# A change to a kernel

A Trainium2 kernel in Tile. Each change is traced through the code before it is run; then its result is given, and at the end why.

## The inputs

From the reference program:

~~~python
D_MODEL = 1024
BATCH = 1
SEQ = 256
DEPTH = 1
SSD_EXPAND = 2
SSD_D_INNER = SSD_EXPAND * D_MODEL
SSD_HEAD_DIM = 64
SSD_HEADS = SSD_D_INNER // SSD_HEAD_DIM
SSD_GROUPS = 4
SSD_HEADS_PER_GROUP = SSD_HEADS // SSD_GROUPS
SSD_STATE = 128
SSD_CONV = 4
SSD_CHUNK = 128
SSD_CONV_CH = SSD_D_INNER + 2 * SSD_GROUPS * SSD_STATE
SSD_DT_MIN = 0.001
SSD_DT_MAX = 0.1
DA_HEAD_DIM = 64
DA_HEADS = D_MODEL // (2 * DA_HEAD_DIM)
DA_V_DIM = 2 * DA_HEAD_DIM
DA_WIDTH = DA_HEADS * 2 * DA_HEAD_DIM
Q_BLOCK = 128
N_BRANCH = 2
D_FF = 2816
EPS = 1e-6
IN_SIZES = [SSD_D_INNER, SSD_CONV_CH, SSD_HEADS, DA_WIDTH, DA_WIDTH, DA_WIDTH, N_BRANCH * D_MODEL]
D_IN_PROJ = sum(IN_SIZES)
IN_SPLITS = np.cumsum(IN_SIZES)[:-1].tolist()
kernel_name = "hybrid_ssd_diffattn_macaron_block"
~~~

The reference program's inputs, by name, type and shape:

~~~text
x: float32 [1, 256, 1024]
ffn1_pre_g: float32 [1, 1024]
ffn1_w_gate: float32 [1, 1024, 2816]
ffn1_w_up: float32 [1, 1024, 2816]
ffn1_w_down: float32 [1, 2816, 1024]
ffn1_post_g: float32 [1, 1024]
mix_pre_g: float32 [1, 1024]
w_in: float32 [1, 1024, 10272]
gate_b: float32 [1, 2048]
ssd_conv_w: float32 [1, 4, 3072]
ssd_conv_b: float32 [1, 3072]
ssd_dt_bias: float32 [1, 32]
ssd_A_log: float32 [1, 32]
ssd_D: float32 [1, 32]
ssd_norm_g: float32 [1, 2048]
ssd_w_branch: float32 [1, 2048, 1024]
da_lambda_q1: float32 [1, 64]
da_lambda_k1: float32 [1, 64]
da_lambda_q2: float32 [1, 64]
da_lambda_k2: float32 [1, 64]
da_subln_g: float32 [1, 128]
da_w_branch: float32 [1, 1024, 1024]
w_out: float32 [1, 1024, 1024]
mix_post_g: float32 [1, 1024]
ffn2_pre_g: float32 [1, 1024]
ffn2_w_gate: float32 [1, 1024, 2816]
ffn2_w_up: float32 [1, 1024, 2816]
ffn2_w_down: float32 [1, 2816, 1024]
ffn2_post_g: float32 [1, 1024]
~~~

## The kernel

This version passes the check below. Parts that the changes do not touch are left out, as marked.

~~~python
from contextlib import ExitStack
import concourse.bass as bass
import concourse.tile as tile
from concourse import mybir
from concourse._compat import with_exitstack
F32 = mybir.dt.float32
F32R = mybir.dt.float32r
AF = mybir.ActivationFunctionType
ALU = mybir.AluOpType
AX = mybir.AxisListType
SILU = "silu_and_others"
EXP_LN = "natural_log_exp_and_others"
SIGMOID = "sigmoid_and_others"
P = 128
T = 256
D = 1024
FF = 2816
KD = D // P
EPS = 1e-6
H_SSD = 32
H_ATT = 8
NEG = -1e30
K4_BUFS = 29
K3_BUFS = 4
K2_BUFS = 7
RAW_BUFS = 3
H_PAD, ACS_PAD = 32, 0
AHEAD = 3
WARM = 5
FILL = 2
TAIL = 3
BG_US = 3.15
QK_US = 2.4
GATE_US = 1.75
SSD_US = 1.55
DOWN = {"f1": "q1 p q2 p q3 ppp", "f2": "q1 p q2 p q3 ppp"}
FIRST, LAST = (1, 2, 3, 5, 7, 6, 4), (1, 6, 7, 2, 5, 3, 4)
BREAK, STOP = object(), object()
@with_exitstack
def tile_hybrid_layer(ctx: ExitStack, tc: tile.TileContext, x, ffn1_pre_g, ffn1_w_gate, ffn1_w_up,
                      ffn1_w_down, ffn1_post_g, mix_pre_g, w_in, gate_b, ssd_conv_w, ssd_conv_b,
                      ssd_dt_bias, ssd_A_log, ssd_D, ssd_norm_g, ssd_w_branch, da_lambda_q1,
                      da_lambda_k1, da_lambda_q2, da_lambda_k2, da_subln_g, da_w_branch, w_out,
                      mix_post_g, ffn2_pre_g, ffn2_w_gate, ffn2_w_up, ffn2_w_down, ffn2_post_g, out):
    nc = tc.nc
    const = ctx.enter_context(tc.tile_pool(name="const", bufs=1))
    sb = ctx.enter_context(tc.tile_pool(name="sb", bufs=1))
    ps = ctx.enter_context(tc.tile_pool(name="ps", bufs=1, space=bass.MemoryType.PSUM))
    dram = ctx.enter_context(tc.tile_pool(name="dram", bufs=1, space=bass.MemoryType.DRAM))
    def k4(shape, name, dt=F32):
        return sb.tile(shape, dt, tag="k4", name=name, bufs=K4_BUFS)
    def k3(shape, name, dt=F32):
        return sb.tile(shape, dt, tag="k3", name=name, bufs=K3_BUFS)
    def k2(shape, name, dt=F32):
        return sb.tile(shape, dt, tag="k2", name=name, bufs=K2_BUFS)
    def jk(shape, name):
        return sb.tile(shape, F32, tag="jk", name=name, bufs=2)
    def tiny(n, name):
        return sb.tile([P, n], F32, tag=f"tiny{n}", name=name, bufs=16 if n <= 2 else 10)
    def pj(name):
        return ps.tile([P, 512], F32, tag="pj", name=name, bufs=3)
    def pjt(name):
        return pj(name).rearrange("p (m t) -> p m t", m=2)
    def bg(shape, name):
        return ps.tile(shape, F32, tag="bg", name=name, bufs=5)
    class Quad:
        PLAIN = {1: 0, 5: 1, 2: 2, 3: 3}
        def __init__(self, i, w, k0, products):
            self.i, self.w, self.k0, self.sums, self.products = i, w, k0, {}, products
            self.uses = [[p for p in products if p in (1, 6)], [5], [p for p in products if p in (2, 4)], [3]]
        def quarter(self, n, p):
            self.uses[n].remove(p)
            return raws[self.i + n // 2][:, :, (n % 2) * 512:(n % 2 + 1) * 512]
        def of_dram(self, k, c):
            return self.w[self.k0 + k * T:self.k0 + (k + 1) * T, c * 512:(c + 1) * 512].rearrange(
                "(j p) c -> p j c", p=P)
        def added(self):
            nc.gpsimd.dma_start(raws[self.i][:, :, 512:], self.of_dram(0, 0), accum_op=ALU.add)
            t = self.sums[7] = k4([P, 2, 512], f"wt{self.i}7")
            nc.sync.dma_start(t, self.of_dram(0, 1))
            nc.gpsimd.dma_start(t, self.of_dram(1, 1), accum_op=ALU.add)
        def give_back(self):
            for j in range(2):
                if raws[self.i + j] is not None and not self.uses[2 * j] and not self.uses[2 * j + 1]:
                    raws[self.i + j] = None
                    load_to(self.i + j + 1 + RAW_BUFS)
        def sum_of(self, p):
            if p not in self.sums:
                n, m = {6: (0, 7), 4: (2, 6)}[p]
                m = self.sum_of(m)
                t = k4([P, 2, 512], f"wt{self.i}{p}")
                nc.vector.tensor_tensor(t, self.quarter(n, p), m, ALU.add)
                self.sums[p] = t
            return self.sums[p]
        def split(self, p):
            load_to(self.i + 2)
            hi = k4([P, 2, 512], f"wqh{self.i}{p}", F32R)
            src = self.quarter(self.PLAIN[p], p) if p in self.PLAIN else self.sum_of(p)
            nc.scalar.copy(hi, src)
            for later in self.products[self.products.index(p) + 1:][:1]:
                if later in (4, 6):
                    self.sum_of(later)
            lo = k4([P, 2, 512], f"wql{self.i}{p}", F32R)
            nc.vector.tensor_sub(lo, src, hi.bitcast(F32))
            self.give_back()
            return lambda kt: hi[:, kt, :], lambda kt: lo[:, kt, :]
    chunks, units, quads = [], [], {}
    def chunk(src, shape):
        units.append((len(chunks), None))
        chunks.append((src, shape))
    def t_chunk(w, k0, c0):
        chunk(w[k0:k0 + D, c0:c0 + T].rearrange("(j p) c -> p j c", p=P), [P, KD, T])
    def s_chunk(w, k0, c0):
        chunk(w[k0:k0 + 512, c0:c0 + 512].rearrange("(j p) c -> p j c", p=P), [P, 4, 512])
    def n_chunk(w, k0):
        chunk(w[k0:k0 + 2 * P, :].rearrange("(j p) c -> p j c", p=P), [P, 2, D])
    def quad(w, k0, products):
        n = len(units)
        for k in (k0, k0 + 2 * P):
            n_chunk(w, k)
        del units[n:]
        q = quads[len(chunks) - 2] = Quad(len(chunks) - 2, w, k0, products)
        units.extend((q, p) for p in products)
    down, QUADS = {}, {}
    for tag, plan in DOWN.items():
        QUADS[tag] = [int(c) for c in plan if c.isdigit()]
        rest = [j for j in range(FF // T) if j // 2 not in QUADS[tag]]
# ... lines 128 to 135 left out
    def ffn_chunks(tag, wg, wu, wd):
        for w in (wg, wu):
            for k0 in (0, 512):
                s_chunk(w[0], k0, 0)
        for j in range(2, FF // T):
            t_chunk(wg[0], 0, j * T)
            t_chunk(wu[0], 0, j * T)
        for kind, j in down[tag]:
            if kind == "q":
                quad(wd[0], j * 2 * T, LAST if j == QUADS[tag][-1] else FIRST)
            else:
                n_chunk(wd[0], j * T)
    ffn_chunks("f1", ffn1_w_gate, ffn1_w_up, ffn1_w_down)
    for c in range(2):
        for k0 in (0, 512):
# ... lines 151 to 169 left out
    for c in range(4):
        n_chunk(w_out[0], c * 2 * P)
    ffn_chunks("f2", ffn2_w_gate, ffn2_w_up, ffn2_w_down)
    raws, splits = [], []
    normed = {"lo": None, "cast": None}
    last_wlo = [None]
    def behind(m, what):
        if normed[what] is not None:
            tc.add_manual_dep(m.ins, normed[what].name, order, reason="behind a norm")
        return m
    taken = [0]
    def load_to(n):
        while len(raws) < min(n, len(chunks)):
            i = len(raws)
            src, shape = chunks[i]
            r = sb.tile(shape, F32, tag="raw", name=f"raw{i}", bufs=RAW_BUFS)
            nj = shape[1] // 4 if i == 0 else shape[1] // 2 if i < 4 else shape[1]
            for j in range(0, shape[1], nj):
                nc.sync.dma_start(r[:, j:j + nj, :], src[:, j:j + nj, :])
            raws.append(r)
            if i in quads:
                quads[i].added()
    def split_steps(ahead=True):
        i, _ = units[len(splits)]
        load_to(i + 1)
# ... lines 195 to 216 left out
    def split_to(n):
        while len(splits) < min(n, len(units)):
            of, p = units[len(splits)]
            if p is not None:
                splits.append(of.split(p))
                continue
            for _ in split_steps():
                pass
    def ahead_of(i, n):
        n *= 4
        while n > 0 and i < len(units):
            n -= 4 if units[i][1] is None else 1
            i += 1
        return i
    def take(ahead=AHEAD):
        i = taken[0]
        taken[0] += 1
        split_to(ahead_of(i, ahead))
        (of, p), w = units[i], splits[i]
        splits[i] = None
        if p is not None:
            return w
        his, los = w
        nj = chunks[of][1][1] // 2
        return (lambda j: his[j // nj][:, j % nj, :], lambda j: los[j // nj][:, j % nj, :])
    def split(hi, lo, src):
        nc.scalar.copy(hi, src)
        nc.vector.tensor_sub(lo, src, hi.bitcast(F32))
    def mm_t(acc, w, act, k0=0, first=True, last=True, ks=range(KD)):
        (wh, wl), (ah, al, _) = w, act
        acc = acc if isinstance(acc, list) else [acc[:, m, :] for m in range(2)]
        for m in range(2):
            cs = slice(m * P, (m + 1) * P)
            for j in ks:
                nc.tensor.matmul(acc[m], wh(j)[:, cs], ah(k0 + j), start=first and j == ks[0], stop=False)
                nc.tensor.matmul(acc[m], wh(j)[:, cs], al(k0 + j), start=False, stop=False)
            for j in ks:
                nc.tensor.matmul(acc[m], wl(j)[:, cs], ah(k0 + j), start=False, stop=last and j == ks[-1])
    def mm_w(dst, name, w, act, scale=None):
        (wh, wl), (ah, _, ahl) = w, act
        for m in range(2):
            acc = pj(f"{name}{m}")
            cs = slice(m * P, (m + 1) * P)
            for j in range(KD):
                if j:
                    nc.tensor.matmul(acc[:, :T], wl(j)[:, cs], ah(j), start=False, stop=False)
                nc.tensor.matmul(acc, wh(j)[:, cs], ahl(j), start=j == 0, stop=j == KD - 1)
                if not j:
                    nc.tensor.matmul(acc[:, :T], wl(j)[:, cs], ah(j), start=False, stop=False)
            if scale is None:
                nc.scalar.copy(dst[:, m, :], acc[:, T:])
                nc.vector.tensor_tensor(dst[:, m, :], acc[:, :T], dst[:, m, :], ALU.add)
# ... lines 269 to 271 left out
    def mm_nat(acc, w, act, k0, first, last, late):
        (wh, wl), (ah, al) = w, act
        pairs = [(ah, wh), (al, wh), (ah, wl)] if late == "w" else [(ah, wh), (ah, wl), (al, wh)]
        terms = [(p, j) for j in range(4) for p in pairs[:2]] if late == "w" else \
            [(p, j) for p in pairs[:2] for j in range(4)]
        terms += [(pairs[2], j) for j in range(4)]
        for i, ((a, b), j) in enumerate(terms):
            nc.tensor.matmul(acc, a(k0 + j), b(j), start=first and i == 0, stop=last and i == 11)
    def mm_both(accs, w, acts, k0, first, last, between={}):
        wh, wl = w
        his = [[(b, a, wh, j) for b in range(2) for a in acts[b]] for j in range(4)]
        los = [[(b, acts[b][0], wl, j) for b in range(2)] for j in range(4)]
        terms = his[0] + his[1] + los[0] + his[2] + los[1] + his[3] + los[2] + los[3]
        for i, (b, x_, w_, j) in enumerate(terms):
            nc.tensor.matmul(accs[b], x_(k0 + j), w_(j), start=first and j == 0 and w_ is wh and x_ is acts[b][0],
                             stop=last and j == 3 and w_ is wl)
            if i + 1 in between:
                between[i + 1]()
    act_since, act_fence, act_last, unit_done = [], [None], [None], {}
    order = mybir.DependencyInfo(mybir.DependencyClass.NoSync, mybir.DependencyReason.DATA)
    def act_table(name):
        f = nc.scalar.preload_act_table_set(name)
        for prev in act_since:
            tc.add_manual_dep(f.ins, prev, order, reason="activation table")
        act_since.clear()
        act_fence[0] = f.ins.name
    def act(*args, **kw):
        a = nc.scalar.activation(*args, **kw)
        if act_fence[0] is not None:
            tc.add_manual_dep(a.ins, act_fence[0], order, reason="activation table")
        act_since.append(a.ins.name)
        act_last[0] = a.ins
    order_of, ordered = [ExitStack()], [False]
    def own_order(*engines):
        if not ordered[0]:
            order_of[0].enter_context(tc.manual_schedule(engines=set(engines)))
            ordered[0] = True
    def free_order():
        order_of[0].close()
        ordered[0] = False
    PE, ACT, DVE, SP = (e.engine for e in (nc.tensor, nc.scalar, nc.vector, nc.sync))
    own_order(PE, ACT, DVE, SP)
    stage_a = const.tile([P, P], F32, name="stage_a")
    stage_b = const.tile([P, P], F32, name="stage_b")
    stage_f = const.tile([KD, P + H_PAD], F32, name="stage_f")[:, :P]
    nc.scalar.dma_start(stage_f, ffn1_pre_g[0].rearrange("(c p) -> c p", p=P))
    h = const.tile([P, 2, D], F32, name="h")
# ... lines 319 to 325 left out
    zeros = const.tile([P, P], F32, name="zeros")
    nc.vector.memset(zeros, 0.0)
    ident = const.tile([P, P], F32, name="ident")
# ... lines 329 to 331 left out
    small = const.tile([P, 2], F32, name="small")
# ... lines 333 to 335 left out
    ones = const.tile([P, P], F32, name="ones")
    nc.gpsimd.memset(ones, 1.0)
    pw = pj("warm")[:, :P]
    def warm(n):
        for i in range(n):
            nc.tensor.matmul(pw, zeros, zeros, start=True, stop=True)
    warm(WARM)
    cols_f = const.tile([P, KD], F32, name="cols_f")
# ... lines 344 to 346 left out
    cols_a = const.tile([P, P], F32, name="cols_a")
    col, gain_rows = {}, []
    row = 0
    for name, v in (("mx", mix_pre_g), ("f2", ffn2_pre_g),
                    ("ng", ssd_norm_g), ("cb", ssd_conv_b), ("sg", da_subln_g)):
        n = v.shape[1] // P
# ... lines 353 to 357 left out
    def new_u(tag):
        for i in range(2):
            uT[i] = sb.tile([P, 4, 2, T], F32R, tag="u8", name=f"u{i}_{tag}", bufs=2)
    act_u = (lambda j: uT[j // 4][:, j % 4, 0, :], lambda j: uT[j // 4][:, j % 4, 1, :],
             lambda j: uT[j // 4][:, j % 4, :, :])
    uh, ul, _ = act_u
    def sum_sq(ss, src, fold, name):
        junk = jk([P, 512], name)[:, :src.shape[1]]
        nc.scalar.activation(junk, src, AF.Square, scale=(fold / D) ** 0.5, accum_out=ss)
    def rstd_of(ss, fold, name):
        r = tiny(1, name)
        nc.gpsimd.tensor_scalar(r, ss[:, 0:1], ss[:, 1:2], fold * EPS, ALU.add, ALU.add)
        f = nc.gpsimd.tensor_tensor(r, r, nhalf, ALU.pow)
        last_pool[0] = f.ins
        return r
    last_pool, last_unit = [None], [None]
    def transposed(b, q, src, name):
        pu = bg([P, 4, P], f"pu_{name}{b}{q}")
        for i in range(4):
            nc.tensor.transpose(pu[:, i, :], src[:, i * P:(i + 1) * P], ident)
        return pu
    def gained(pu, q, g, hi, lo):
        for i in range(4):
            nc.scalar.activation(hi[:, i, :], pu[:, i, :], AF.Identity, scale=g(q * 4 + i))
        for i in range(4):
            nc.vector.scalar_tensor_tensor(lo[:, i, :], pu[:, i, :], g(q * 4 + i), hi[:, i, :].bitcast(F32),
                                           ALU.mult, ALU.subtract)
    def turn(b, q, src, g, to, name):
        pu = transposed(b, q, src, name)
        gained(pu, q, g, *to(q))
        return pu
    def in_u(b):
        bs = slice(b * P, (b + 1) * P)
        return lambda q: (uT[q][:, :, 0, bs], uT[q][:, :, 1, bs])
    def of_block(to):
        parts = [to(q) for q in range(2)]
        return lambda j: parts[j // 4][0][:, j % 4, :], lambda j: parts[j // 4][1][:, j % 4, :]
    def square(ss, b, q, tag, eng=None):
        src = h[:, b, halves[q]]
        if eng is nc.vector:
            nc.vector.scalar_tensor_tensor(jk([P, 512], f"sq_{tag}{b}{q}"), src, 1.0 / D, src, ALU.mult,
                                           ALU.mult, accum_out=ss[:, q:q + 1])
        else:
            sum_sq(ss[:, q:q + 1], src, 1.0, f"sq_{tag}{b}{q}")
    def rms(b, tag):
        ss = tiny(2, f"ss_{tag}{b}")
        for q in range(2):
            square(ss, b, q, tag)
        return rstd_of(ss, 1.0, f"r_{tag}{b}")
    def unit(b, q, r, tag, eng):
        un = k2([P, 512], f"un_{tag}{b}{q}")
        last_unit[0] = eng.tensor_scalar(un, h[:, b, halves[q]], r, None, ALU.mult).ins
        return un
    def diag(r, tag):
        dr = k2([P, P], f"dr_{tag}")
        last_pool[0] = nc.gpsimd.tensor_scalar(dr, ident, r, None, ALU.mult).ins
        return dr
    def on_rows(rb, dr, tag):
        nc.tensor.matmul(rb, ones, dr, start=True, stop=True)
        rbs = k2([P, P], f"rbs_{tag}")
        nc.scalar.copy(rbs, rb)
        return rbs
    def rescaled(pus, rbs, g, tag):
        out = []
        for q in range(2):
            us = k2([P, 4, P], f"us_{tag}{q}")
            for i in range(4):
                nc.vector.scalar_tensor_tensor(us[:, i, :], pus[q][:, i, :], g(q * 4 + i), rbs, ALU.mult,
                                               ALU.mult)
            out.append(us)
        return out
    def set_u(b, us):
        for q in range(2):
            split(*in_u(b)(q), us[q])
    def norm_half(n, b, q, acc, pg, fold, tag, cs=slice(0, 512)):
        if q == 0:
            n["ss"] = tiny(2, f"sp_{tag}{b}")
        sum_sq(n["ss"][:, q:q + 1], acc[:, cs], fold, f"jp_{tag}{b}{q}")
        if q == 0 and fold > 1.0:
            n["e"] = tiny(1, f"ep_{tag}{b}")
            nc.vector.tensor_scalar(n["e"], n["ss"][:, 0:1], fold * EPS, None, ALU.add)
        if ("og", q) not in n:
            n["og", q] = k2([P, 512], f"og_{tag}{b}{q}")
        n["mul"] = nc.vector.tensor_tensor(n["og", q][:, cs], acc[:, cs], pg[:, halves[q]][:, cs], ALU.mult).ins
    def norm_quarter(n, b, q, acc, pg, fold, tag, cs, after):
        ss, e = tiny(1, f"sq_{tag}{b}"), tiny(1, f"eq_{tag}{b}")
        sum_sq(ss, acc[:, cs], fold, f"jq_{tag}{b}{q}")
        n["og", q] = k2([P, 512], f"og_{tag}{b}{q}")
        m = nc.vector.tensor_tensor(n["og", q][:, cs], acc[:, cs], pg[:, halves[q]][:, cs], ALU.mult)
        tc.add_manual_dep(m.ins, after.ins.name, order, reason="behind the last products")
        nc.vector.tensor_scalar(e, ss, n["e"], None, ALU.add)
        n["e"] = e
    def rstd_act(ss, e, name):
        r = tiny(1, name)
        act(r, ss[:, 1:2], AF.Ln, bias=e)
        act(r, r, AF.Exp, scale=-0.5)
        return r
    def norm_end(n, b, fold, tag):
        if fold > 1.0:
            r = rstd_act(n["ss"], n["e"], f"rp_{tag}{b}")
            n["exp"] = act_last[0]
        else:
            r = rstd_of(n["ss"], fold, f"rp_{tag}{b}")
        for q in range(2):
            hq = h[:, b, halves[q]]
            n["h"] = nc.vector.scalar_tensor_tensor(hq, n["og", q], r, hq, ALU.mult, ALU.add).ins
    def load_gain(v, name):
        pg = k4([P, D], name)
        nc.gpsimd.dma_start(pg, v[0].partition_broadcast(P))
        return pg
    def mm_n(acc, acts, ready, turned, begun=lambda: None, pairs=None, begin=True, taken_all=lambda: None, norms=None,
             half=lambda b, q: None, quarters=(), tail=None):
        pairs = pairs or range(len(acts) // 2)
        n = len(pairs)
        held = []
        def one(i, w, parts, late=True, others=True, cs=slice(0, 512), to=None):
            wh, wl = w
            for kt in range(2):
                ah, al = acts[2 * pairs[i] + kt]
                for b, qs in parts:
                    ts = slice(b * P, (b + 1) * P)
                    for x_, w_ in ((ah, wh), (al, wh), (ah, wl)):
                        if not (late if kt == 1 and w_ is wl else others):
                            continue
                        for q in qs:
                            nc.tensor.matmul(acc[b][q][:, cs] if to is None else to, x_[:, ts],
                                             w_(kt)[:, halves[q]][:, cs],
                                             start=to is not None and kt == 0 and x_ is ah and w_ is wh or
                                             begin and i == 0 and kt == 0 and x_ is ah and w_ is wh,
                                             stop=i == n - 1 and kt == 1 and w_ is wl)
                if i == 0:
                    begun()
        for i in range(n):
            w = take(min(n - i, AHEAD))
            if i < n - TAIL:
                one(i, w, ((0, (0, 1)), (1, (0, 1))))
            else:
                held.append((i, w))
        taken_all()
        own_order(PE)
        for q in range(2):
            for i, w in held:
                one(i, w, ((0, (q,)),), late=not norms or q == 1 or i < n - 1)
                if norms and q == 1 and i == n - TAIL:
                    one(*held[-1], ((0, (0,)),), others=False)
                    half(0, 0)
            if not norms or q == 1:
                half(0, q)
        ready(0)
        split_to(ahead_of(taken[0], AHEAD - 2))
        if norms:
            normed["lo"] = norms[0]["h"]
        split_to(ahead_of(taken[0], AHEAD - 1))
        for q in range(2):
            for i, w in held:
                if q == 1 and i == n - TAIL:
                    turned()
                if quarters and q == 1 and i == n - 1:
                    for cs, to in zip(quarters, (None, tail)):
                        one(i, w, ((1, (q,)),), cs=cs, to=to)
                else:
                    one(i, w, ((1, (q,)),))
            half(1, q)
        if not norms:
            split_to(ahead_of(taken[0], AHEAD))
        ready(1)
        if norms:
            if len(splits) < len(units):
                steps = split_steps()
                normed["lo"] = norms[1]["mul"]
                next(steps)
                normed.update(lo=norms[1]["h"], cast=norms[1]["exp"])
                for _ in steps:
                    pass
            normed.update(unit_done)
    def sums_of(g, even, odd):
        bs = (slice(0, P), slice(P, T))
        v = k4([P, 4, 2, P], f"sv{g}")
        hi, lo = ((k3 if g < 3 else k4)([P, 3, 2, P], f"s{n}{g}", F32R) for n in "hl")
        more = k2([P, 2, 2, P], f"s4{g}", F32R)
        nc.vector.tensor_sub(v[:, 0], even[:, :, bs[1]], odd[:, :, bs[1]])
        nc.vector.tensor_sub(v[:, 2], even[:, :, bs[0]], even[:, :, bs[1]])
        nc.vector.tensor_sub(v[:, 1], v[:, 0], even[:, :, bs[0]])
        nc.vector.tensor_tensor(v[:, 3], odd[:, :, bs[0]], v[:, 1], ALU.add)
        split(hi, lo, v[:, 0:3])
        split(more[:, 0], more[:, 1], v[:, 3])
        return ([hi[:, i] for i in range(3)] + [more[:, 0]], [lo[:, i] for i in range(3)] + [more[:, 1]])
    def mm_quads(acts, sums, tag):
        bank = {p: bg([P, 512], f"acc_{tag}p{p}") for p in (2, 3, 5, 4, 8)}
        bank.update({p: pj(f"acc_{tag}p{p}") for p in (1, 6, 7)})
        acc = [[bank[2], bank[3]], [bank[4], bank[8]]]
        begun, n_quads = set(), max(n for n, (kind, j) in enumerate(down[tag]) if kind == "q") + 1
        of_quads = down[tag][:n_quads]
        def mm(p, x_, w_, last):
            nc.tensor.matmul(bank[p], x_, w_, start=p not in begun, stop=last and p in (1, 5, 6, 7))
            begun.add(p)
        for n, (kind, j) in enumerate(of_quads):
            last = n == n_quads - 1
            if kind == "p":
                wh, wl = take()
                for kt in range(2):
                    ah, al = acts[2 * j + kt]
                    for b in range(2):
                        ts = slice(b * P, (b + 1) * P)
                        for x_, w_ in ((ah, wh), (al, wh), (ah, wl)):
                            for q in range(2):
                                p = ((2, 3), (4, 8))[b][q]
                                mm(p, x_[:, ts], w_(kt)[:, halves[q]], False)
                continue
            sh, sl = sums[j]
            for p in LAST if last else FIRST:
                wh, wl = take()
                for kt in range(2):
                    if p in (1, 2, 4):
                        k, b = {1: (0, 0), 2: (2, 0), 4: (2, 1)}[p]
                        ah, al = (x_[:, b * P:(b + 1) * P] for x_ in acts[4 * j + k + kt])
                    else:
                        ah, al = (x_[{5: 0, 6: 1, 7: 2, 3: 3}[p]][:, kt, :] for x_ in (sh, sl))
                    for x_, w_ in ((ah, wh), (al, wh), (ah, wl)):
                        mm(p, x_, w_(kt), last and kt == 1 and w_ is wl)
            sums[j] = None
        p1, u2, u3, u4, c4 = (k2([P, 512], f"{n}_{tag}") for n in ("p1", "u2", "u3", "u4", "c4"))
        add = lambda o, a, b: nc.vector.tensor_tensor(o, a, b, ALU.add)
        def combine():
            nc.scalar.copy(p1, bank[1])
            m = add(u2, bank[6], p1)
            tc.add_manual_dep(m.ins, last_wlo[0].name, order, reason="behind the last chunk's weights")
            add(u3, bank[7], u2)
            nc.vector.tensor_sub(u4, bank[5], u2)
            nc.vector.tensor_sub(c4, bank[5], u3)
        return acc, [[p1, u4], [u3, c4]], combine, [j for kind, j in down[tag][n_quads:]]
    class Norm:
        def __init__(self, tag, g):
            self.tag, self.g, self.pus = tag, g, []
            new_u(tag)
            self.to0 = in_u(0)
            self.left = []
        def block0(self):
            for q in range(2):
                self.turn0(q)
            self.r0 = rms(0, self.tag)
        def turn0(self, q):
            self.pus.append(turn(0, q, h[:, 0, halves[q]], self.g, self.to0, self.tag))
        def unit1(self, scalar):
            if scalar:
                ss, e = tiny(2, f"ss_{self.tag}1"), tiny(1, f"e_{self.tag}1")
                square(ss, 1, 0, self.tag)
                nc.scalar.activation(e, ss[:, 0:1], AF.Identity, bias=eps_c)
                square(ss, 1, 1, self.tag)
                r = rstd_act(ss, e, f"r_{self.tag}1")
                unit_done["cast"] = act_last[0]
            else:
                r = rms(1, self.tag)
            self.un = [unit(1, q, r, self.tag, nc.vector) for q in range(2)]
            unit_done["lo"] = last_unit[0]
        def turn1(self, q):
            turn(1, q, self.un[q], self.g, in_u(1), self.tag)
        def products(self, evict, at):
# ... lines 616 to 618 left out
            for b in range(2):
                act = of_block(self.to0 if b == 0 else in_u(1))
                for i in range(2):
# ... lines 622 to 626 left out
                            f()
                    if b == 1:
                        evict(b, i, acc, None)
                    else:
                        self.left.append(lambda i=i, acc=acc: evict(0, i, acc, self.r0))
            free_order()
        def turns1(self):
            for q in range(2):
                self.turn1(q)
        def settle(self):
            for f in self.left:
                f()
            self.left.clear()
        def rescale(self):
            rbs = on_rows(bg([P, P], f"rb_{self.tag}"), diag(self.r0, self.tag), self.tag)
            set_u(0, rescaled(self.pus, rbs, self.g, self.tag))
    ov = out[0].rearrange("(b p) d -> p b d", p=P)
    def store(b):
        for q, eng in enumerate((nc.sync, nc.scalar)):
            eng.dma_start(ov[:, b, halves[q]], h[:, b, halves[q]])
    def ffn(post_v, tag, ready, turned, then, products):
        gu = []
        gh = k4([P, 4, T], f"gh_{tag}0", F32R)
        gl = k4([P, 4, T], f"gl_{tag}0", F32R)
        gu += [(gh[:, m, :], gl[:, m, :]) for m in range(4)]
        sgs = []
        def evict(b, i, acc, r):
            if i == 0:
                sgs.append(k2([P, 512], f"sg_{tag}b{b}"))
                act(sgs[b], acc, AF.Silu, scale=1.0 if r is None else r)
            elif r is None:
                nc.vector.tensor_tensor(sgs[b], acc, sgs[b], ALU.mult)
            else:
                nc.vector.scalar_tensor_tensor(sgs[b], acc, r, sgs[b], ALU.mult, ALU.mult)
        def back(b):
            bs = slice(b * P, (b + 1) * P)
            pt_ = bg([P, 4, P], f"pt_{tag}{b}")
            for m in range(4):
                nc.tensor.transpose(pt_[:, m, :], sgs[b][:, m * P:(m + 1) * P], ident)
            split(gh[:, :, bs], gl[:, :, bs], pt_)
        products(evict, back)
        back(1)
        del sgs
        then()
        sums = {}
        for j in range(2, FF // T):
            if j % 2 == 0:
                gh = k4([P, 4, T], f"gh_{tag}{j}", F32R)
                gl = k4([P, 4, T], f"gl_{tag}{j}", F32R)
            o = (j % 2) * 2
            gu += [(gh[:, o + m, :], gl[:, o + m, :]) for m in range(2)]
            sg = k2([P, 2, T], f"sg_{tag}{j}")
            mm_w(sg, f"pg_{tag}{j}", take(), act_u)
            act(sg, sg, AF.Silu)
            su = k2([P, 2, T], f"su_{tag}{j}")
            mm_w(su, f"pup_{tag}{j}", take(), act_u)
            nc.vector.tensor_tensor(sg, su, sg, ALU.mult)
            split(gh[:, o:o + 2, :], gl[:, o:o + 2, :], sg)
            if j // 2 in QUADS[tag]:
                if j % 2:
                    sums[j // 2] = sums_of(j // 2, even, sg)
                else:
                    even = sg
        act_table(EXP_LN)
        acc, rest, combine, pairs = mm_quads(gu, sums, tag)
        pg = load_gain(post_v, f"pg_{tag}")
        norms = [{}, {}]
        quarters = (slice(0, 256), slice(256, 512)) if tag == "f2" else ()
        tail = pj("tail")[:, :256] if quarters else None
        def half(b, q):
            parts = quarters if b == 1 and q == 1 and quarters else (slice(0, 512),)
            for cs in parts:
                behind(nc.vector.tensor_tensor(rest[b][q][:, cs], acc[b][q][:, cs], rest[b][q][:, cs], ALU.add), "lo")
            for cs in parts[:-1]:
                m = nc.vector.tensor_tensor(rest[b][q][:, parts[-1]], tail, rest[b][q][:, parts[-1]], ALU.add)
                norm_quarter(norms[b], b, q, rest[b][q], pg, 4.0, tag, cs, m)
            norm_half(norms[b], b, q, rest[b][q], pg, 4.0, tag, parts[-1])
        def done(b):
            norm_end(norms[b], b, 4.0, tag)
            ready(b)
        mm_n(acc, gu, done, turned, pairs=pairs, begin=False,
             taken_all=combine, norms=norms, half=half, quarters=quarters, tail=tail)
    new_u("f1")
    raw_u = [[k4([P, 4, 2, P], f"raw_u{b}{q}", F32R) for q in range(2)] for b in range(2)]
    raw_to = [lambda q, b=b: (raw_u[b][q][:, :, 0, :], raw_u[b][q][:, :, 1, :]) for b in range(2)]
    gain_f = lambda j: cols_f[:, j:j + 1]
    pus = [[None] * 2 for _ in range(2)]
    ss_f = [tiny(2, f"ss_f{b}") for b in range(2)]
    def raised(b, q):
        pus[b][q] = transposed(b, q, h[:, b, halves[q]], "f1")
    def raw(b, q):
        gained(pus[b][q], q, gain_f, *raw_to[b](q))
    square(ss_f[0], 0, 0, "f1", nc.vector)
    raised(0, 0)
    warm(1)
    raised(1, 0)
    warm(FILL)
    steps = split_steps(False)
    next(steps)
    raw(0, 0)
    raw(1, 0)
    for _ in steps:
        pass
    square(ss_f[1], 1, 0, "f1")
    load_to(1 + RAW_BUFS)
    def first_products(evict, back):
        acts = [of_block(to) for to in raw_to]
        acc = [[pj(f"pn_f1{b}0") for b in range(2)], None]
        mm_both(acc[0], take(1), acts, 0, True, False, {10: lambda: raised(0, 1), 14: lambda: raised(1, 1)})
        square(ss_f[0], 0, 1, "f1", nc.vector)
        r = [rstd_of(ss_f[0], 1.0, "r_f10")]
        dr = diag(r[0], "f10")
        raw(0, 1)
        raw(1, 1)
        rb = bg([P, 2, P], "rb_f1")
        rbs = []
        w = take(1)
        square(ss_f[1], 1, 1, "f1")
        r.append(rstd_of(ss_f[1], 1.0, "r_f11"))
        dr1 = diag(r[1], "f11")
        us = []
        def second():
            rbs.append(on_rows(rb[:, 0, :], dr, "f10"))
            us.append(rescaled(pus[0], rbs[0], gain_f, "f10"))
            ws.append(take(1))
        ws = []
        mm_both(acc[0], w, acts, 4, False, True,
                {8: second, 18: lambda: rbs.append(on_rows(rb[:, 1, :], dr1, "f11"))})
        w2, us = ws[0], us[0]
        set_u(0, us)
        acc[1] = [pj("pn_f101"), bg([P, 512], "pn_f111")]
        for b in range(2):
            evict(b, 0, acc[0][b], r[b])
        us = rescaled(pus[1], rbs[1], gain_f, "f11")
        mm_both(acc[1], w2, acts, 0, True, False)
        w = take(1)
        set_u(1, us)
        mm_both(acc[1], w, acts, 4, False, True)
        split_to(5)
        for b in range(2):
            evict(b, 1, acc[1][b], r[b])
        free_order()
        back(0)
    def gains():
        after_start.append(last_pool[0])
        with tc.issue_after(after_start[0]):
            for row, n, v in gain_rows:
                nc.gpsimd.dma_start(stage_a[row:row + n, :], v[0].rearrange("(c p) -> c p", p=P))
        pt = bg([P, P], "pt_cols")
        nc.tensor.transpose(pt[:, :n_a], stage_a[:n_a, :], ident[:n_a, :n_a])
        nc.vector.tensor_copy(cols_a[:, :n_a], pt[:, :n_a])
    after_start = []
    def next_norm(tag, name):
        g = lambda j: cols_a[:, col[name] + j:col[name] + j + 1]
        made = []
        def ready(b):
            if b == 0:
                made.append(Norm(tag, g))
            else:
                made[0].unit1(tag == "mx")
        return made, ready, lambda: made[0].block0()
    made, ready, turned = next_norm("mx", "mx")
    ffn(ffn1_post_g, "f1", ready, turned, gains, first_products)
    norm = made[0]
    late = tc.issue_after(after_start[0])
    late.__enter__()
    nc.gpsimd.dma_start(stage_b[:96, :], ssd_conv_w[0].rearrange("k (c p) -> (k c) p", p=P))
    dsk = const.tile([P, 2], F32, name="dsk")
# ... lines 795 to 797 left out
    cols_b = const.tile([P, 112], F32, name="cols_b")
# ... lines 799 to 801 left out
    m3 = const.tile([P, 3, P], F32, name="m3")
# ... lines 803 to 807 left out
    ones_r = const.tile([P, P], F32R, name="ones_r")
    nc.gpsimd.tensor_copy(ones_r, ones)
    after_m = const.tile([P, P], F32, name="after_m")
# ... lines 811 to 813 left out
    dneg = const.tile([P, 3 * P], F32, name="dneg")
    for o, n, off in ((0, P, 0), (P, T, P)):
        v = dneg[:, o:o + n]
        nc.gpsimd.iota(v, pattern=[[1, n]], base=-off, channel_multiplier=-1,
                       allow_small_or_imprecise_dtypes=True)
        nc.gpsimd.affine_select(out=v, in_=v, compare_op=ALU.is_ge, fill=NEG, base=off,
                                pattern=[[-1, n]], channel_multiplier=1)
    dtb = const.tile([P, H_SSD], F32, name="dtb")
    nc.gpsimd.dma_start(dtb, ssd_dt_bias[0].partition_broadcast(P))
    aexp = const.tile([P, H_SSD], F32, name="aexp")
    nc.gpsimd.dma_start(aexp, ssd_A_log[0].partition_broadcast(P))
    lv = const.tile([P, 4, 64], F32, name="lv")
# ... lines 826 to 829 left out
    def evict_v(b, c, acc, r):
        if r is None:
            nc.scalar.copy(vt[c][:, b, :], acc)
        else:
            nc.scalar.activation(vt[c][:, b, :], acc, AF.Identity, scale=r)
# ... lines 835 to 837 left out
    g8 = const.tile([P, 1], F32, name="g8")
    nc.vector.tensor_scalar(g8, cols_a[:, col["sg"]:col["sg"] + 1], 0.8, None, ALU.mult)
    pdt = pj("pdt")[:, :T]
    for jj in range(2):
        for a in (uh, ul):
            for i in range(4):
                k = i * 2 + jj
                nc.tensor.matmul(pdt[i * H_SSD:(i + 1) * H_SSD, :], wdt[:, k, :], a(k).bitcast(F32),
                                 start=jj == 0 and a is uh, stop=jj == 1 and a is ul)
    dtT = k2([P, T], "dtT")
    nc.scalar.copy(dtT, pdt)
# ... lines 849 to 852 left out
    dx = const.tile(shp, F32, name="dx")
    nc.vector.tensor_reduce(dx, ptd.rearrange("p b (i h) -> p b h i", i=4), AX.X, ALU.add)
    nc.vector.tensor_tensor(dx, dx, dtb.unsqueeze(1).to_broadcast(shp), ALU.add)
    e = const.tile(shp, F32, name="dte")
    w2 = const.tile(shp, F32, name="dtw2")
    pol = const.tile(shp, F32, name="dtp")
    dt = const.tile(shp, F32, name="dt")
    lp = const.tile([P, 2, 64], F32, name="lp")
    lvv = lv.rearrange("p (a b) d -> p a b d", b=2)
    tc.keep_in_program_order(nc.vector.tensor_tensor(lp, lvv[:, :, 0, :], lvv[:, :, 1, :], ALU.mult))
    ld = const.tile([P, 2], F32, name="ld")
    nc.vector.tensor_reduce(ld, lp, AX.X, ALU.add)
    act(ld, ld, AF.Exp)
    nlam = const.tile([P, 1], F32, name="nlam")
# ... lines 867 to 882 left out
    av = const.tile(shp, F32, name="av")
    nc.vector.scalar_tensor_tensor(av, dt, -1.0, aexp.unsqueeze(1).to_broadcast(shp), ALU.mult, ALU.mult)
    cw = lambda k, c: cols_b[:, k * 24 + c:k * 24 + c + 1]
    def conv(acc, c0, dst):
        for m in range(2):
            c = c0 + m
            nc.scalar.activation(dst[:, m, :], acc[:, m, :], AF.Identity, scale=cw(3, c),
                                 bias=cols_a[:, col["cb"] + c:col["cb"] + c + 1])
            for s in (1, 2, 3):
                nc.vector.scalar_tensor_tensor(dst[:, m, s:], acc[:, m, :T - s], cw(3 - s, c), dst[:, m, s:],
                                               ALU.mult, ALU.add)
        act(dst, dst, AF.Silu)
    acs = const.tile([P, 3 * H_SSD + ACS_PAD], F32, name="acs")[:, :3 * H_SSD].rearrange("p (a h) -> p a h", a=3)
    acd = dram.tile([H_SSD, T], F32, name="acd")
    def cumulated():
        pac = bg([P, 512], "pac")
        for b in range(2):
            nc.tensor.matmul(pac[:H_SSD, b * P:(b + 1) * P], av[:, b, :], tri, start=True, stop=True)
        nc.tensor.matmul(pac[:, 256:288], tri, av[:, 0, :], start=True, stop=True)
        nc.tensor.matmul(pac[:, 288:320], tri, av[:, 1, :], start=True, stop=True)
        nc.tensor.matmul(pac[:, 320:352], after_m, av[:, 0, :], start=True, stop=True)
        acT = k2([H_SSD, T], "acT")
        nc.scalar.activation(acT, pac[:H_SSD, :T], AF.Copy, scale=-1.0)
        nc.scalar.copy(acs, pac[:, 256:352].rearrange("p (a h) -> p a h", a=3))
        nc.gpsimd.dma_start(acd, acT)
# ... lines 908 to 910 left out
        acc = k2([P, 2, T], f"bc{i}")
# ... lines 912 to 918 left out
    def cb_work():
        for g in range(4):
            pc = bg([P, 3 * P], f"pcb{g}")
            nc.tensor.matmul(pc[:, P:], bT[:, g, :P], cT[:, g, :], start=True, stop=True)
            nc.tensor.matmul(pc[:, :P], bT[:, g, P:], cT[:, g, P:], start=True, stop=True)
            nc.vector.tensor_tensor(cbm[g], pc, m3.rearrange("p a b -> p (a b)"), ALU.mult)
            yield 0.5
# ... lines 926 to 929 left out
    def ssd_work(groups):
        for g in groups:
            X = k4([P, 2, 512], f"X{g}")
# ... lines 933 to 942 left out
            for hf in range(2):
# ... lines 944 to 946 left out
                for pr in range(2):
                    E = k3([P, 2, 3 * P], f"E{g}{hf}{pr}")
# ... lines 949 to 961 left out
            for c in (3, 2, 1, 0):
                for keys in range(2):
                    for i in range(2):
# ... lines 965 to 968 left out
                        if last is not None:
                            tc.add_manual_dep(m.ins, last.ins.name, order, reason="together")
# ... lines 971 to 976 left out
    def ssd_norm(groups):
# ... lines 978 to 1006 left out
        while todo or under_way:
            if todo and len(under_way) < 2:
                under_way.append(todo.pop(0))
            for w in list(under_way):
                us = next(w, None)
                if us is None:
                    under_way.remove(w)
                else:
# ... lines 1015 to 1020 left out
    class Head:
        def __init__(self, hd, pair):
            self.hd, self.pair = hd, pair
        def scores(self):
            hd = self.hd
            qh = qT[hd // 4][:, hd % 4, :]
            kh = kT[hd // 4][:, hd % 4, :]
            self.psc = [bg([P, 3 * P], f"psc{hd}{m}") for m in range(2)]
            for m, psc in enumerate(self.psc):
                ms = slice(m * 64, (m + 1) * 64)
                nc.tensor.matmul(psc[:, :P], qh[ms, :P], kh[ms, :P], start=True, stop=True)
                nc.tensor.matmul(psc[:, P:], qh[ms, P:], kh[ms, :], start=True, stop=True)
        def softmax(self):
            hd = self.hd
# ... lines 1035 to 1038 left out
            nmv = nm.rearrange("p (m b) -> p m b", b=3)
            nc.vector.tensor_reduce(nm, s.rearrange("p m (b k) -> p (m b) k", k=P), AX.X, ALU.max, negate=True)
            nc.vector.tensor_tensor(nmv[:, :, 1], nmv[:, :, 1], nmv[:, :, 2], ALU.min)
            sm = tiny(4, f"sm{hd}")
# ... lines 1043 to 1047 left out
        def combine(self):
            s, smv = self.s, self.smv
            c = tiny(2, f"c{self.hd}")
            nc.vector.reciprocal(c, smv[:, 1, :])
            nc.vector.scalar_tensor_tensor(c, c, nlam, smv[:, 0, :], ALU.mult, ALU.mult)
            nc.vector.scalar_tensor_tensor(self.pair.eps[:, self.hd % 2, :], smv[:, 0, :], EPS, smv[:, 0, :],
                                           ALU.mult, ALU.mult)
            for qb in range(2):
                s0 = s[:, 0, blk[qb]]
                nc.vector.scalar_tensor_tensor(s0, s[:, 1, blk[qb]], c[:, qb:qb + 1], s0, ALU.mult, ALU.add)
        def turn(self):
            pa = bg([P, 3 * P], f"pa{self.hd}")
            for i3 in range(3):
                nc.tensor.transpose(pa[:, i3 * P:(i3 + 1) * P], self.s[:, 0, i3 * P:(i3 + 1) * P], ident)
            self.aT = k2([P, 3 * P], f"aT{self.hd}")
            nc.scalar.copy(self.aT, pa)
            self.s = None
        def values(self):
            i, aT = self.hd % 2, self.aT
            if i == 0:
                self.pair.po = bg([P, 2, 2, P], f"po{self.hd // 2}")
            po = self.pair.po
            hs = slice((self.hd % 4) * P, (self.hd % 4 + 1) * P)
            vh = vt[self.hd // 4]
            nc.tensor.matmul(po[:, i, 0, :], aT[:, :P], vh[:, 0, hs], start=True, stop=True)
            nc.tensor.matmul(po[:, i, 1, :], aT[:, P:T], vh[:, 0, hs], start=True, stop=False)
            nc.tensor.matmul(po[:, i, 1, :], aT[:, T:], vh[:, 1, hs], start=False, stop=True)
    class Pair:
        def __init__(self, hp):
            self.hp = hp
            self.eps = tiny(4, f"eps{hp}").rearrange("p (i b) -> p i b", b=2)
        def norm(self):
            po = self.po.rearrange("p i b e -> p (i b) e")
            self.o = k2([P, 4, P], f"o{self.hp}")
            nc.scalar.activation(self.o, po, AF.Square)
            r = tiny(4, f"ro{self.hp}")
            nc.vector.tensor_reduce(r, self.o, AX.X, ALU.add)
            nc.vector.scalar_tensor_tensor(r, r, 1.0 / P, self.eps.rearrange("p i b -> p (i b)"), ALU.mult,
                                           ALU.add)
            act(r, r, AF.Ln)
            act(r, r, AF.Exp, scale=-0.5)
            nc.vector.tensor_tensor(self.o, po, r.unsqueeze(2).to_broadcast([P, 4, P]), ALU.mult)
        def turn(self):
# ... lines 1091 to 1097 left out
            elif hp == 2:
                o8 = sb.tile([P, 4, 2, T], F32R, tag="u8", name="o8", bufs=2)
# ... lines 1100 to 1107 left out
    def att_work():
        pairs = [Pair(hp) for hp in range(H_ATT // 2)]
        heads = [Head(hd, pairs[hd // 2]) for hd in range(H_ATT)]
        for n in range(H_ATT // 2 + 2):
            here, old = heads[2 * n:2 * n + 2], heads[2 * n - 2:2 * n] if n else []
# ... lines 1113 to 1117 left out
            for head in old:
                head.turn()
            if old and opens:
                opens.pop()()
            for head in here:
# ... lines 1123 to 1125 left out
            if old:
                for head in old:
                    head.values()
                pairs[n - 1].norm()
                yield 1.8
                if n == H_ATT // 2:
                    yield BREAK
            if n >= 2:
                pairs[n - 2].turn()
                yield 0.8
    class Background:
        def __init__(self):
            self.q, self.due = [], 0.0
        def add(self, g):
            self.q.append(g)
        def run(self, us):
            self.due += us
            while self.due > 0 and self.q:
                step = next(self.q[0], STOP)
                if step is STOP:
                    self.q.pop(0)
                elif step is BREAK:
                    if us < 10 ** 6:
                        break
# ... lines 1150 to 1153 left out
        def drain(self):
            self.run(10 ** 6)
# ... lines 1156 to 1188 left out
    own_order(PE)
    def natural(name, n, hi, lo, evict, us, then=lambda: None):
        accs = [pj(f"{name}{b}") for b in range(2)]
        for i in range(n):
            w = take()
            for b in range(2):
                bs = slice(b * P, (b + 1) * P)
                mm_nat(accs[b], w, (lambda k: hi(k)[:, bs], lambda k: lo(k)[:, bs]), i * 4, i == 0, i == n - 1, "u")
                if i == n - 1:
                    evict(b, accs[b])
                back.run(us)
            if i == 0:
                then()
    def open_gates():
        act_table(SIGMOID)
        for t in gt[0] + gt[1]:
            act(t, t, AF.Sigmoid)
        act_table(EXP_LN)
# ... lines 1207 to 1213 left out
            def gate(b, acc):
                nc.vector.tensor_tensor(gt[half][b][:, halves[q]], acc, gb[:, halves[q]], ALU.add)
            natural(f"pgt{half}{q}", 2, uh, ul, gate, GATE_US)
    opens.append(open_gates)
    while yl[3] is None:
        back.run(0.1)
    for q in range(2):
        def gated(b, acc):
            t = gt[0][b][:, halves[q]]
            nc.vector.tensor_tensor(t, acc, t, ALU.mult)
        natural(f"pws{q}", 4, lambda j: yh[j // 4][:, j % 4, :], lambda j: yl[j // 4][:, j % 4, :], gated, SSD_US)
    yh = yl = None
    while turned_pairs[0] < 2:
        back.run(0.1)
    mg, merges = [], []
    def turn_merged(n):
        for q, b, t, mh, ml in merges[:n]:
            pt = bg([P, 4, P], f"pmg{q}{b}")
            for m in range(4):
                nc.tensor.transpose(pt[:, m, :], t[:, m * P:(m + 1) * P], ident)
            bs = slice(b * P, (b + 1) * P)
            split(mh[:, :, bs], ml[:, :, bs], pt)
        del merges[:n]
    def attended():
        back.drain()
        act_table(SILU)
    for q in range(2):
# ... lines 1241 to 1243 left out
        def merge(b, acc):
            t0, t1 = gt[0][b][:, halves[q]], gt[1][b][:, halves[q]]
            nc.vector.tensor_tensor(t1, acc, t1, ALU.mult)
            nc.vector.tensor_tensor(t1, t1, t0, ALU.add)
            merges.append((q, b, t1, mh, ml))
        natural(f"pwd{q}", 2, lambda j: oh[j // 4][:, j % 4, :], lambda j: ol[j // 4][:, j % 4, :], merge,
                SSD_US if q == 0 else 0.0, (attended, lambda: turn_merged(2))[q])
    pg = load_gain(mix_post_g, "pg_mx")
    acc = [[bg([P, 512], f"acc_mx{b}{q}") for q in range(2)] for b in range(2)]
    made, ready, turned = next_norm("f2", "f2")
    def mixed(b):
        n = {}
        for q in range(2):
            norm_half(n, b, q, acc[b][q], pg, 1.0, "mxp")
        norm_end(n, b, 1.0, "mxp")
        ready(b)
    mm_n(acc, mg, mixed, turned, lambda: turn_merged(1))
    norm = made[0]
    ffn(ffn2_post_g, "f2", store, lambda: None, lambda: None, lambda evict, back: norm.products(
        evict, {3: [norm.turns1], 5: [norm.settle, norm.rescale], 7: [lambda: back(0)]}))
    free_order()
_INS = ['x', 'ffn1_pre_g', 'ffn1_w_gate', 'ffn1_w_up', 'ffn1_w_down', 'ffn1_post_g', 'mix_pre_g', 'w_in',
# ... lines 1266 to 1269 left out
_OUTS = [((1, 256, 1024), 'float32')]
def kernel(**inputs):
# ... lines 1272 to 1275 left out
    from concourse.bass_utils import run_bass_kernel_spmd as _run
    nc = _bacc.Bacc("TRN2", target_bir_lowering=False, num_devices=1)
    arrays, args = {}, []
    for name in _INS:
        a = _np.ascontiguousarray(inputs[name])
        arrays[f"in_{name}_dram"] = a
        args.append(nc.dram_tensor(f"in_{name}_dram", a.shape, _mybir.dt.from_np(a.dtype), kind="ExternalInput").ap())
    for i, (shape, dtype) in enumerate(_OUTS):
        dt = _mybir.dt.from_np(_np.dtype(dtype))
        args.append(nc.dram_tensor(f"out_{i}_dram", shape, dt, kind="ExternalOutput").ap())
# ... lines 1286 to 1291 left out
~~~

## The check

Each version is built for the chip and then run in the instruction-level simulator with its race detector on. The run must end, and the outputs must be finite and agree with the reference within bounds. A version can fail by a data race, a semaphore race, a deadlock, NaN or inf, wrong values, a read of memory that it has not written, or a refusal by the build. The simulator fills memory that was never written with NaN and refuses most reads of bytes that still belong to an earlier tile. Tile gives a tile its slot at its first write; tiles of one tag take their slots in the order in which the code first writes them, while other ready work may be reordered; a deadlock over slots is found when the kernel is built. The race detector takes semaphore waits and drains, with what follows from them, as order. Queue order serves between TensorE's matmuls and transposes, except in the row-tile case below; on another engine it does not order a compute instruction's write after an earlier compute instruction's read, whatever the distance. It also counts as data races, when nothing orders them, two engines on one PSUM bank and 32-partition quadrant, reads included; two matmuls from different row tiles of one tiling mode into one bank and quadrant; and two Pool instructions in which different Q7 cores both read or both write the same 16 partitions, the cores being counted from each operand's start partition. A wait on an engine's compute instruction covers its earlier compute instructions. Most reads of SBUF or PSUM bytes last written under another tensor's name are refused, padding included.

## Change 1, to the kernel above

~~~diff
--- before.py
+++ after.py
@@ -33,7 +33,7 @@
 QK_US = 2.4
 GATE_US = 1.75
 SSD_US = 1.55
-DOWN = {"f1": "q1 p q2 p q3 ppp", "f2": "q1 p q2 p q3 ppp"}
+DOWN = {"f1": "q1 q2 q3 q4 ppp", "f2": "q1 q2 q3 q4 ppp"}
 FIRST, LAST = (1, 2, 3, 5, 7, 6, 4), (1, 6, 7, 2, 5, 3, 4)
 BREAK, STOP = object(), object()
 @with_exitstack
@@ -465,7 +465,7 @@
         pg = k4([P, D], name)
         nc.gpsimd.dma_start(pg, v[0].partition_broadcast(P))
         return pg
-    def mm_n(acc, acts, ready, turned, begun=lambda: None, pairs=None, begin=True, taken_all=lambda: None, norms=None,
+    def mm_n(acc, acts, ready, turned, begun=lambda: None, pairs=None, begin=lambda b, q: True, taken_all=lambda: None, norms=None,
              half=lambda b, q: None, quarters=(), tail=None):
         pairs = pairs or range(len(acts) // 2)
         n = len(pairs)
@@ -483,7 +483,7 @@
                             nc.tensor.matmul(acc[b][q][:, cs] if to is None else to, x_[:, ts],
                                              w_(kt)[:, halves[q]][:, cs],
                                              start=to is not None and kt == 0 and x_ is ah and w_ is wh or
-                                             begin and i == 0 and kt == 0 and x_ is ah and w_ is wh,
+                                             begin(b, q) and i == 0 and kt == 0 and x_ is ah and w_ is wh,
                                              stop=i == n - 1 and kt == 1 and w_ is wl)
                 if i == 0:
                     begun()
@@ -704,7 +704,7 @@
         def done(b):
             norm_end(norms[b], b, 4.0, tag)
             ready(b)
-        mm_n(acc, gu, done, turned, pairs=pairs, begin=False,
+        mm_n(acc, gu, done, turned, pairs=pairs, begin=lambda b, q: b == q == 1,
              taken_all=combine, norms=norms, half=half, quarters=quarters, tail=tail)
     new_u("f1")
     raw_u = [[k4([P, 4, 2, P], f"raw_u{b}{q}", F32R) for q in range(2)] for b in range(2)]
~~~

### Trace

1. The hunks, in order.
- `DOWN`: both plans become "q1 q2 q3 q4 ppp". `QUADS[tag]` becomes [1,2,3,4]. This touches the weight chunk order, tags `raw`, `k4`, `k3`, `k2`, and the start flags on the PSUM banks in `mm_quads`.
- `mm_n` signature: `begin` becomes a function of (b, q), true by default.
- `one`: `begin(b, q)` enters the `start=` flag of `acc[b][q]`.
- `ffn`: `begin=lambda b, q: b == q == 1`, which concerns `acc[1][1]` only.

2. The plan. `FF // T` = 11. With QUADS [1,2,3,4], `rest` holds the j with `j // 2` outside it: 0, 1, 10. Three "p", three chunks. The old plan had 0, 1, 8, 9, 10 for five "p", which agrees. Lines 128 to 135, which build `down`, are left out. Quad 4 has `k0 = 4*2*T` = 2048, rows 2048 to 2559, inside 2816. `acts[4*4 + 2 + 1]` = 19 of 22 entries. All in range.

3. Who starts each bank? `acc = [[bank[2], bank[3]], [bank[4], bank[8]]]`, and `mm` sets `start=p not in begun`. `n_quads` = 4, and `of_quads` now holds no "p" entry. FIRST contains 1 to 7, so quad 1 starts banks 1 to 7. Bank 8 was written only in the "p" branch, through `((2, 3), (4, 8))[b][q]`. `mm_quads` no longer writes it, so `mm_n` must start it.

4. Does `mm_n` start bank 8 once? `pairs` has 3 entries, n = 3, `TAIL` = 3, so `i < n - TAIL` never holds and all three are held. Block 0 runs with `begin(0, q)` false and adds onto banks 2 and 3. Block 1, q = 0 adds onto bank 4. At q = 1, i = 0, kt = 0, `ah`, `wh`, the flag is true, with `cs` the full 512 columns. At i = 1 it is false. For f2, at i = 2 = n − 1, columns 0:256 accumulate in bank 8, and columns 256:512 go to `tail` with its own start. `half` adds both. The Trainium skill, PSUM — Partial Sum Buffer, states that a first matmul clears the written-bits of its whole bank on the 32-partition quadrants it writes and then overwrites. Bank 8 is its own tile, so no other group loses bits. The mixer call has n = 4, and the default returns true at i = 0 as before. The flags are right.

5. The first write of bank 8 moves later, after `turned()`, which is called at `q == 1 and i == n - TAIL` just before `one(...)`. For f1, `turned` is `made[0].block0()`: `turn0` for q = 0, 1, each taking a `bg` tile `pu_mx0q`. Can the five `bg` slots hold this?
- After the quads: banks 2, 3, 5, 4 hold four slots, one is free.
- Bank 5 is freed after `combine`. Banks 2 and 3 are freed after `half(0, q)`.
- At `turned()`: bank 4 plus two `pu` make three, bank 8 makes four.
None of these releases depends on bank 8, so the slots suffice. For f2 `turned` does nothing.

6. `sums_of` now runs for g = 1, 2, 3, 4. `hi, lo` use `k3 if g < 3 else k4`, so `k3` holds 2 × 2 = 4 = `K3_BUFS`, unchanged. g = 4 puts `sh4`, `sl4` in `k4`.

7. `k2` has 7 slots. `more` (`s4g`) stays until product 3 of its quad. At j = 9, `s41`, `s42`, `s43`, `even` (sg8), sg9 and su9 make six. su9 is freed after the multiply, and `s44` makes six again. At j = 10, four `s4` plus sg10 and su10 make six, once sg8 and sg9 are read. Are `Norm` tiles live? `un`, `us`, `dr` and `rbs` are consumed before the loop. `p1, u2, u3, u4, c4` are first written in `combine`; LAST reads `s44` at product 3, and five more tiles fit in seven.

8. `k4` has 29 slots; count the peak.
- `gh`, `gl`: j = 0, 2, 4, 6, 8, 10 give 12. `gh0` and `gh10` live to the end, the others until their quad.
- Sums: 2 before, 4 now, plus the passing `sv`.
- At j = 10: 16 fixed, 13 left. A plain chunk uses `his[j // nj]`, `los[j // nj]` with `nj` half the chunk, so four tiles; the allocation in `split_steps` is left out. `take` of wg10 splits three units ahead: wg10, wu10 and four products of quad 1, 4 + 4 + 8 = 16, plus `wt7` and `wt6`.
That run-ahead existed with 14 fixed. Does exceeding the slots close a cycle? A split written early waits for a slot. The matmuls of wg10 need only its four tiles, written earlier in tag order. The splits that do not fit wait at least until wg10 frees its four, and so does the sum `wt6`. The schedule here is free: `free_order()` ends `first_products` and `products`.

9. Inside the quads, `take` looks ahead 12 products: up to 24 tiles requested, far over 29 with the fixed tiles. They wait in write order, and each product frees two. A difference remains: quads now follow each other directly. `added()` writes `wt7` of the next quad at load time, ahead of the current splits in tag order. With `RAW_BUFS` = 3, only one further quad can be begun. Held at worst: 16 fixed, `wt7` twice, `wt6`, `wt4` make 20. Nine slots remain against two per product, so progress continues. `give_back` depends only on the quad's own `uses`.

10. Last quad into the plain chunks. All three held chunks need 12 tiles together, with `pg`, `gh0`, `gl0`, `gh10`, `gl10`: 17. The old plan also ended quad, "ppp", with at least as many `gh` tiles live. The mixer's long-lived `k4` tiles are read out before the f2 loop ends.

11. Weighing. No fault is certain. The riskiest new access is the late first write to bank 8, closed by `begin(b, q) and i == 0 and kt == 0 and x_ is ah and w_ is wh`. The remaining risk is a slot deadlock on `k4` or `k2` found at build, since two more `k4` tiles and one more `k2` tile are held; the counts leave room. Rounding grows a little with a fourth quad. The version is expected to pass.

Verdict before the run: it passes the check (chance of passing: 66 in 100).

### Result

The version passed the check. It also gave the right result on a Trainium2 chip.

## Why change 1 passed

A near version read memory that it had not written, or went out of bounds:

~~~text
RuntimeError: Attempt to read data for psum tensor acc_f1p8_1435 (id: 55) accessed memory that's potentially conflicting with
  - acc_f1p2_1431 (line 65, id: 51)
~~~

From that version to this one:

~~~diff
--- before.py
+++ after.py
@@ -466,5 +466,5 @@
         nc.gpsimd.dma_start(pg, v[0].partition_broadcast(P))
         return pg
-    def mm_n(acc, acts, ready, turned, begun=lambda: None, pairs=None, begin=True, taken_all=lambda: None, norms=None,
+    def mm_n(acc, acts, ready, turned, begun=lambda: None, pairs=None, begin=lambda b, q: True, taken_all=lambda: None, norms=None,
              half=lambda b, q: None, quarters=(), tail=None):
         pairs = pairs or range(len(acts) // 2)
@@ -484,5 +484,5 @@
                                              w_(kt)[:, halves[q]][:, cs],
                                              start=to is not None and kt == 0 and x_ is ah and w_ is wh or
-                                             begin and i == 0 and kt == 0 and x_ is ah and w_ is wh,
+                                             begin(b, q) and i == 0 and kt == 0 and x_ is ah and w_ is wh,
                                              stop=i == n - 1 and kt == 1 and w_ is wl)
                 if i == 0:
@@ -705,5 +705,5 @@
             norm_end(norms[b], b, 4.0, tag)
             ready(b)
-        mm_n(acc, gu, done, turned, pairs=pairs, begin=False,
+        mm_n(acc, gu, done, turned, pairs=pairs, begin=lambda b, q: b == q == 1,
              taken_all=combine, norms=norms, half=half, quarters=quarters, tail=tail)
     new_u("f1")
~~~

The riskiest place is `acc[1][1]`, which is `bank[8]`. In the earlier kernel `begin=False` was safe because the "p" branch of `mm_quads` wrote banks `((2, 3), (4, 8))` with `start=p not in begun`. The new plan has no "p" among the quads and FIRST holds only 1 to 7, so `mm_quads` never writes bank 8. Its first write is now in `one`, and `begin=lambda b, q: b == q == 1` with `begin(b, q) and i == 0 and kt == 0 and x_ is ah and w_ is wh` sets the start flag there once, over all 512 columns. Banks 2, 3 and 4 go on accumulating.

The rule comes from the Trainium skill, PSUM — Partial Sum Buffer: a matmul without the first flag adds where the written-bit is set, and the bits belong to the physical bank.

The near version kept `begin=False`. Its message shows `acc_f1p8_1435` read in bytes of `acc_f1p2_1431`, so bank 8 reused that `bg` slot. The reader is likely the first unstarted matmul, adding onto bank 2's old sum. On a chip that would likely give wrong values without an error (not run).

The trace in hindsight. Steps 3 and 4 decided it: bank 8 lost its starter and `begin(b, q)` restores it.

Step 8, "plus `wt7` and `wt6`": the four products split are 1, 2, 3, 5; `wt6` is made in the fifth, the split of 7.

Step 9, "only one further quad can be begun": the split of 6 forms `wt4`, and `give_back` then loads two quads ahead and calls its `added()`. The count of 20 stands.

Step 2 rested on the left-out building of `down`, step 8 on `split_steps`, step 10 on `down` and left-out mixer lines. The result settles the doubts over `k4`, `k2` slots and rounding.

To carry over. When a change of plan removes a branch of matmuls, list for each PSUM tile that holds one accumulation group which matmul now writes it first and check that exactly that one carries the start flag. Where the written-bit is set, a tile in a reused slot otherwise accumulates onto the earlier tile's sum, which the simulator refused here.
